# A change to a kernel

A Trainium2 kernel in Tile. Each change is traced through the code before it is run; then its result is given, and at the end why.

## The inputs

From the reference program:

~~~python
D_MODEL = 1024
BATCH = 1
SEQ = 256
DEPTH = 2
F32 = jnp.float32
CTX_LEN = 256
GRID_W = 64
N_EVEN = (DEPTH + 1) // 2
N_ODD = DEPTH // 2
N_MOD = 6
NORM_EPS = 1e-6
ML_HEADS = 4
ML_DH = 128
ML_W = ML_HEADS * ML_DH
ML_CHUNK = 64
AT_HEADS = 8
AT_KV = 2
AT_G = AT_HEADS // AT_KV
AT_DH = 64
AT_W = AT_HEADS * AT_DH
AT_KVW = AT_KV * AT_DH
Q_BLOCK = 128
ROPE_THETA = 10000.0
ROPE_NF = AT_DH // 4
EV_SPLITS = (ML_W, 2 * ML_W, 3 * ML_W, 4 * ML_W, 4 * ML_W + 4 * ML_HEADS,
             4 * ML_W + 4 * ML_HEADS + AT_W, 4 * ML_W + 4 * ML_HEADS + AT_W + AT_KVW)
EV_IN = 4 * ML_W + 4 * ML_HEADS + AT_W + 2 * AT_KVW
EV_MIX = ML_W + AT_W
S5_W = 512
S5_GSIZE = 16
S5_GROUPS = S5_W // S5_GSIZE
S5_N = 64
S5_CHUNK = 128
SSD_HEADS = 8
SSD_P = 64
SSD_W = SSD_HEADS * SSD_P
SSD_G = 2
SSD_N = 128
SSD_CONV = 3
SSD_CHUNK = 128
SSD_CONV_CH = SSD_W + 2 * SSD_G * SSD_N
OD_SPLITS = (S5_W, S5_W + SSD_W, S5_W + SSD_W + SSD_CONV_CH)
OD_MIX = S5_W + SSD_W
MOE_GROUPS = 4
~~~

The reference program's inputs, by name, type and shape:

~~~text
x: float32 [1, 256, 1024]
c: float32 [1, 1024]
ctx: float32 [1, 256, 1024]
c_ctx: float32 [1024]
ada_w: float32 [2, 1024, 6144]
ada_b: float32 [2, 6144]
norm_mix: float32 [2, 1024]
norm_ffn: float32 [2, 1024]
ev_w_in: float32 [1, 1024, 2832]
ev_w_out: float32 [1, 1024, 1024]
ml_gate_b: float32 [1, 16]
ml_norm: float32 [1, 512]
at_q_norm: float32 [1, 64]
at_k_norm: float32 [1, 64]
od_w_in: float32 [1, 1024, 2064]
od_w_out: float32 [1, 1024, 1024]
s5_a_re: float32 [1, 2, 32, 64]
s5_a_im: float32 [1, 2, 32, 64]
s5_log_dt: float32 [1, 2, 32]
s5_b_re: float32 [1, 2, 32, 64, 16]
s5_b_im: float32 [1, 2, 32, 64, 16]
s5_c_re: float32 [1, 2, 32, 16, 64]
s5_c_im: float32 [1, 2, 32, 16, 64]
s5_d: float32 [1, 512]
s5_glu_w: float32 [1, 512, 512]
s5_glu_b: float32 [1, 512]
ssd_conv_w: float32 [1, 3, 1024]
ssd_conv_b: float32 [1, 1024]
ssd_dt_bias: float32 [1, 2, 8]
ssd_a_log: float32 [1, 2, 8]
ssd_d: float32 [1, 8]
ssd_norm: float32 [1, 512]
moe_gr_w: float32 [2, 1024, 4]
moe_gr_b: float32 [2, 4]
moe_er_w: float32 [2, 1024, 16]
moe_er_b: float32 [2, 16]
moe_w_gate: float32 [2, 16, 1024, 512]
moe_w_up: float32 [2, 16, 1024, 512]
moe_w_down: float32 [2, 16, 512, 1024]
~~~

## The kernel

This version passes the check below. Parts that the changes do not touch are left out, as marked.

~~~python
import math
from itertools import chain
from contextlib import ExitStack, contextmanager
import concourse.bass as bass
import concourse.tile as tile
from concourse import mybir
from concourse._compat import with_exitstack
from concourse.bass import ds
F32 = mybir.dt.float32
F32R = mybir.dt.float32r
BF = mybir.dt.bfloat16
I32 = mybir.dt.int32
# ... lines 13 to 15 left out
AX = mybir.AxisListType
PSUM = bass.MemoryType.PSUM
DRAM = bass.MemoryType.DRAM
D = 1024
KD = 8
T = 512
NT = 4
EPS = 1e-6
NEG = -1.0e30
class Net:
    def __init__(self, ctx, tc, a):
        self.tc, self.nc, self.a = tc, tc.nc, a
        self.n, self.shsc, self.md, self.mcol, self.bgw, self.pools = 0, {}, {}, {}, iter(()), []
        ctx.enter_context(tc.manual_schedule(engines={mybir.EngineType.SP}))
        self.const = ctx.enter_context(tc.tile_pool(name="const", bufs=1))
        self.dr = ctx.enter_context(tc.tile_pool(name="dr", bufs=1, space=DRAM))
    @contextmanager
    def sub(self, name, **sb):
        with self.tc.tile_pool(name=name, bufs=1, reuse_waits="tile") as p:
            self.pools.append((p, sb))
            yield
            self.pools.pop()
    @contextmanager
    def phase(self, name, ps, **sb):
        with self.tc.tile_pool(name=name + "s", bufs=2, reuse_waits="tile") as self.sm, self.sub(name, **sb), \
                self.tc.tile_pool(name=name + "p", bufs=1, space=PSUM, reuse_waits="tile") as self.pp:
            self.npb = ps
            yield
    def nm(self, s):
        self.n += 1
        return f"{s}_{self.n}"
    def t(self, tag, shape, dt=F32):
        p, sb = next(x for x in reversed(self.pools) if tag in x[1])
        if isinstance(sb[tag], str):
# ... lines 50 to 55 stand in the diff
        (eng or self.nc.vector).tensor_sub(lo, src, hi.bitcast(F32))
    def mm3(self, p, x, y, first, last):
        mm = self.nc.tensor.matmul
        mm(p, x[0], y[0], start=first, stop=False)
        mm(p, x[0], y[1], start=False, stop=False)
        mm(p, x[1], y[0], start=False, stop=last)
    def rsqrt(self, out, v, scale=1.0):
# ... lines 63 to 68 left out
        for it in range(3):
# ... lines 70 to 73 left out
            nc.vector.scalar_tensor_tensor(zn, t, 3.0, z, op0=ALU.subtract, op1=ALU.mult)
            z, f = zn, f * -2.0
        nc.vector.tensor_scalar(out, z, scale / f, None, op0=ALU.mult)
    def setup(self):
        nc, c = self.nc, self.const
# ... lines 79 to 83 left out
        nc.gpsimd.iota(jp, pattern=[[1, 128]], base=0, channel_multiplier=-1,
                       allow_small_or_imprecise_dtypes=True)
        self.ident = c.tile([128, 128], F32, name="ident")
        nc.vector.tensor_scalar(self.ident, jp, 0.0, None, op0=ALU.is_equal)
# ... lines 88 to 90 left out
    def load_x(self):
        self.xs = [self.const.tile([128, 2, D], F32, name=self.nm("x"), tag="x", bufs=2) for _ in range(2)]
        return [self.nc.sync.dma_start(self.xs[g], self.a[nm][0].rearrange("(i p) f -> p i f", p=128))
                for g, nm in enumerate(("ctx", "x"))]
    def x(self, i):
        return self.xs[i // 2][:, i % 2, :]
    def ada_part(self, l, v):
# ... lines 98 to 100 left out
        for k in range(KD):
            for h in range(2):
                w = self.t("w", [128, D])
                nc.sync.dma_start(w, src[:, k, 2048 * v + D * h:2048 * v + D * h + D])
# ... lines 105 to 113 left out
    def ada_a(self, l):
        nc = self.nc
        cols = self.sm.tile([128, 3, KD], F32, name=self.nm("acol"), tag="acol", bufs=1)
        for i in range(2):
            nc.sync.dma_start(cols[:, i, :], self.a["ada_b"][l, i * D:(i + 1) * D].rearrange("(p k) -> p k", k=KD))
# ... lines 119 to 125 left out
        for b in range(4):
            if b % 2:
                nc.scalar.copy(rows[:, b * 128:(b + 1) * 128], p[:, b * 128:(b + 1) * 128])
            else:
                nc.vector.tensor_copy(rows[:, b * 128:(b + 1) * 128], p[:, b * 128:(b + 1) * 128])
            nc.tensor.transpose(ptv[:, b, :], rows[:, b * 128:(b + 1) * 128], self.ident)
        sh = self.const.tile([128, 2, KD], F32, name=self.nm("sh"), tag="shc", bufs=2)
        sc = self.const.tile([128, 2, KD], F32, name=self.nm("sc"), tag="scc", bufs=2)
        v4 = pt.rearrange("q (b j r) -> q j b r", b=4, j=4)
        for o, j, c in ((sc, 2, 1), (sh, 0, 0)):
# ... lines 136 to 138 left out
            if c:
                nc.vector.tensor_mul(sc, sc, cols[:, 2, None, :].to_broadcast([128, 2, KD]))
        self.shsc[l] = sh, sc
    def ada_b(self, l):
        nc = self.nc
        self.mcol[l] = self.const.tile([128, 2, 2, KD], F32, name=self.nm("mcol"), tag="mcol", bufs=2)
        md = self.md[l] = self.dr.tile([2, 4096], F32, name=self.nm("mod"))
        for b in range(2):
# ... lines 147 to 158 left out
            for q in range(4):
                nc.tensor.transpose(pt[:, q * 128:(q + 1) * 128], bias[:, q * 128:(q + 1) * 128], self.ident)
# ... lines 161 to 164 left out
            for r in range(2):
                nc.gpsimd.dma_start(md[r, b * 2048:(b + 1) * 2048].rearrange("(j f) -> j f", j=4), bias[r:r + 97:32, :])
            yield
    def bg(self, n=1000):
        for _ in range(n):
            with self.tc.high_priority():
# ... lines 171 to 176 left out
    def bcast(self, md, r, v, *hold):
        t = self.t("s4", [128, D])
        ap = md[r:r + 1, v * D:(v + 1) * D]
        self.after(self.nc.gpsimd.dma_start(t, ap.to_broadcast([128, D])), *hold)
        return t
    def rstd(self, tiles):
        nc = self.nc
        n = len(tiles)
        ss = self.sm.tile([128, n], F32, name=self.nm("ss"), tag="ss")
        for j, i in enumerate(tiles):
            scr = self.t("s2", [128, D], BF)
            nc.scalar.activation(scr, self.x(i), AF.Square, accum_out=ss[:, j:j + 1])
        v = self.sm.tile([128, n], F32, name=self.nm("vv"), tag="vv")
        nc.vector.tensor_scalar(v, ss, 1.0 / D, EPS, op0=ALU.mult, op1=ALU.add)
# ... lines 191 to 193 left out
    def xnT(self, out, chunked=False, mid=lambda: None):
        nc = self.nc
        rs = [self.rstd((i,)) for i in range(NT)]
        for g in range(2):
            xn = []
            for i in range(2):
                t = self.t("s4", [128, D])
                nc.vector.tensor_scalar(t, self.x(2 * g + i), rs[2 * g + i], None, op0=ALU.mult)
                xn.append(t.rearrange("q (d b) -> q b d", b=KD))
# ... lines 203 to 205 left out
                p = self.ps(tag=("ps", "a", "b")[kp % 3])
# ... lines 207 to 222 left out
    def h1T(self, out, xT, sh, sc, chunked=False):
# ... lines 224 to 234 left out
ML_H = 4
# ... lines 236 to 243 left out
class Even(Net):
# ... lines 245 to 261 left out
        self.rt = self.t("rt", [128, 2, 2, 2, 64])
# ... lines 263 to 288 left out
    def attn_prep(self, ax, i, qT, kT, va):
        nc = self.nc
        ss = self.sm.tile([128, 10], F32, name=self.nm("qss"), tag="qss")
# ... lines 292 to 300 left out
        kp = self.t("kp", [128, 128])
        for j, (c0, nh) in enumerate(((16, 8), (528, 2))):
            src = ax[:, c0:c0 + 64 * nh]
            dst = self.t("s2", [128, 512])[:, :64 * nh]
# ... lines 305 to 307 left out
            else:
                t = self.t("s2", [128, 512])[:, :64 * nh]
                s4 = src.rearrange("p (h r s f) -> p h r s f", r=2, s=2, f=16)
# ... lines 311 to 405 left out
    def mlstm(self, cols, nM, qT, kT, v1, hh):
        nc = self.nc
        ss = self.sm.tile([128, NT, ML_H], F32, name="mss", bufs=1)
        scr = self.t("scr", [128, 128])
        for h in range(ML_H):
            W = []
            for d in range(2):
# ... lines 413 to 432 left out
                W.append((w, offs, where))
            for sb in range(4):
# ... lines 435 to 437 left out
                for d in range(2):
                    w, offs, _ = W[d]
                    for _, a, b in e_pieces(d, sb):
                        n, off = (b - a) * 128, offs[sb, a]
                        nc.vector.tensor_mul(w[:, off:off + n], w[:, off:off + n], s[:, a * 128 - t0:b * 128 - t0])
            for tb in range(4):
                pn = self.ps([128, 2, 129], "b")
                for d in range(2):
                    w, _, where = W[d]
# ... lines 447 to 455 left out
                t = self.t("s2", [128, 128])
                nc.scalar.activation(t, pn[:, 0, 0:128], AF.Copy, scale=den[:, 2, 0:1])
                nc.vector.scalar_tensor_tensor(hh[:, tb, h, :], pn[:, 1, 0:128], den[:, 2, 1:2], t, op0=ALU.mult, op1=ALU.add)
                nc.scalar.activation(scr, hh[:, tb, h, :], AF.Square, accum_out=ss[:, tb, h:h + 1])
        def fin(mixM):
            v = self.sm.tile([128, NT, ML_H], F32, name="mv", bufs=1)
            nc.vector.tensor_scalar(v, ss, 1.0 / 128, EPS, op0=ALU.mult, op1=ALU.add)
            r = self.sm.tile([128, NT, ML_H], F32, name="mr", bufs=1)
            self.rsqrt(r, v)
            for tb in range(4):
                p = self.ps(tag="b")
                for h in range(ML_H):
                    nc.vector.tensor_scalar(hh[:, tb, h, :], hh[:, tb, h, :], r[:, tb, h:h + 1], None, op0=ALU.mult)
                    nc.tensor.transpose(p[:, h * 128:(h + 1) * 128], hh[:, tb, h, :], self.ident)
# ... lines 470 to 472 left out
    def even(self, hT, bg):
        nc, src = self.nc, self.a["ev_w_in"][0]
        bg = iter(bg)
        qTa, kv = (self.const.tile([128, n, T], F32, name=self.nm("x"), tag="x", bufs=2) for n in (4, 2))
        kTa, va = kv[:, 0, :], kv[:, 1, :].rearrange("p (i d) -> p i d", i=NT)
        gp = self.t("s2", [128, NT, 128])
        nc.gpsimd.memset(gp, 0.0)
        ax = [self.t("s4", [128, 784]) for _ in range(NT)]
        for j, (c0, c1) in enumerate(((0, 262), (262, 524), (524, 784))):
            w = self.in_w(src, 2048 + c0, 2048 + c1)
            for i in range(NT):
                p = self.ps([128, c1 - c0])
                self.nat(p, hT, w, i)
                if (i + j) % 2:
                    nc.scalar.copy(ax[i][:, c0:c1], p)
# ... lines 488 to 493 left out
        mlg = self.t("rt", [128, 512])
        nc.gpsimd.dma_start(mlg, self.a["ml_norm"].to_broadcast([128, 512]))
        mixA = [self.t("mA", [128, 4, T], F32R) for _ in range(2)]
# ... lines 497 to 500 left out
        for j, dst in enumerate((qT, kT)):
            for hp in range(2):
                w = self.in_w(src, 512 * j + 256 * hp, 512 * j + 256 * hp + 256)
                for h in range(2 * hp, 2 * hp + 2):
                    p = self.ps()
                    self.tra(p, hT, w, (h % 2) * 128)
                    if j:
                        nc.vector.tensor_scalar(dst[:, h, :], p, 128 ** -0.5, None, op0=ALU.mult)
                    else:
                        nc.scalar.copy(dst[:, h, :], p)
# ... lines 511 to 532 left out
        mixM = [self.t("hT", [128, 4, T], F32R) for _ in range(2)]
# ... lines 534 to 536 left out
    def out_proj0(self, mix):
# ... lines 538 to 540 left out
        ws = []
        for c, tags in enumerate((("wh", "wl"), ("wh", "wl"), ("hT", "hT"), ("m8", "m8"))):
            f = slice(256 * c, 256 * c + 256)
# ... lines 544 to 546 left out
            ws.append(self.split_w(loads, 256, tags, hold=(self.lastW, self.lastP)))
        def mm(p, i, c4):
            for k in range(KD):
                self.mm3(p, self.hk(mix, k, slice(i * 128, i * 128 + 128)), [z[:, k, :] for z in ws[c4]], k == 0, k == KD - 1)
        self.out_proj(mm, 0, range(NT), (self.lastP,))
    def out_proj(self, mm, l, tiles, hold):
        nc, g = self.nc, {}
        conds = sorted({0 if i < 2 else 1 for i in tiles})
        for r in conds:
            g[r] = self.bcast(self.md[l], r, 0, *hold)
        self.moe_prep(l, len(tiles), conds, hold)
        for j, i in enumerate(tiles):
            r = 0 if i < 2 else 1
            ss = self.sm.tile([128, 4], F32, name=self.nm("ss"), tag="ss")
            lg = self.ps([128, 20], "o")
            for c4 in range(4):
                c = slice(c4 * 256, c4 * 256 + 256)
                p = self.ps([128, 256], ("ps", "a")[c4 % 2])
                mm(p, i, c4)
                with self.tc.high_priority():
# ... lines 567 to 573 stand in the diff
            self.even_consts()
            first = self.ada_a(0)
            for _ in range(8):
                next(first)
            self.load_x()
            for _ in range(8):
                next(first)
            xT = [self.t("m8", [128, 4, T]) for _ in range(2)]
            self.xnT(xT)
            next(first, None)
            self.bgw = chain(self.ada_b(0), self.ada_a(1), self.ada_b(1))
            mix = self.even(self.h1T(self.h1_tiles(), xT, *self.shsc[0]), EVEN_BG)
# ... lines 586 to 601 left out
NE = 16
class Moe(Even):
    def moe_consts(self):
        nc, c = self.nc, self.const
        self.tri = c.tile([128, 128], BF, name="tri")
        nc.vector.tensor_scalar(self.tri, self.jp, 0.0, None, op0=ALU.is_gt)
# ... lines 608 to 614 stand in the diff
        nc.gpsimd.iota(self.irow, pattern=[[1, 4], [0, 16]], base=0, channel_multiplier=0, allow_small_or_imprecise_dtypes=True)
        self.w4 = c.tile([128, 4], F32, name="w4")
        nc.gpsimd.iota(self.w4, pattern=[[-1, 4]], base=4, channel_multiplier=0, allow_small_or_imprecise_dtypes=True)
    def first_max(self, v, nt):
        nc = self.nc
        m = self.sm.tile([128, nt], F32, name=self.nm("fm"), tag="fm", bufs=4)
        nc.vector.tensor_reduce(m, v, axis=AX.X, op=ALU.max)
        k = self.sm.tile([128, nt, 4], F32, name=self.nm("fk"), tag="fk")
        nc.vector.tensor_tensor(k, v, m[:, :, None].to_broadcast([128, nt, 4]), op=ALU.is_equal)
        nc.vector.tensor_mul(k, k, self.w4[:, None, :].to_broadcast([128, nt, 4]))
        km = self.sm.tile([128, nt], F32, name=self.nm("fn"), tag="fn")
        nc.vector.tensor_reduce(km, k, axis=AX.X, op=ALU.max)
        oh = self.sm.tile([128, nt, 4], F32, name=self.nm("foh"), tag="foh", bufs=3)
        nc.vector.tensor_tensor(oh, k, km[:, :, None].to_broadcast([128, nt, 4]), op=ALU.is_equal)
# ... lines 629 to 635 stand in the diff
        rb = self.sm.tile([128, 20], F32, name=self.nm("rb"), tag="rb", bufs=1)
        nc.sync.dma_start(rb[:, 0:4], self.a["moe_gr_b"][l:l + 1, :].to_broadcast([128, 4]))
        nc.sync.dma_start(rb[:, 4:20], self.a["moe_er_b"][l:l + 1, :].to_broadcast([128, 16]))
        cols = self.mcol[l]
        self.rwA, self.rcst, self.As = {}, {}, {}
        for c in conds:
# ... lines 642 to 646 left out
            self.rcst[c] = self.sm.tile([128, 20], F32, name=self.nm("rcst"), tag=f"rcst{c}", bufs=1)
            nc.vector.tensor_add(self.rcst[c], p, rb)
            t = self.t("m8", [128, 2, D])
            for v in (2, 1):
# ... lines 651 to 657 stand in the diff
        q = self.ps([128, 2, 128], "b")
        xT = self.t("s2", [128, 2, 128])
        for k in range(2):
            nc.tensor.transpose(q[:, k, :], x[:, chunk * 256 + k * 128:chunk * 256 + k * 128 + 128], self.ident)
        nc.vector.tensor_copy(xT, q)
        for k in range(2):
            kk = 2 * chunk + k
            nc.tensor.matmul(p, xT[:, k, :], self.rwA[c][:, kk, :], start=(kk == 0), stop=(kk == KD - 1))
        if chunk < 3:
            return
        v = self.sm.tile([128, 2], F32, name=self.nm("vv"), tag="vv")
        nc.vector.tensor_reduce(v[:, 0:1], ss, axis=AX.X, op=ALU.add)
        nc.vector.tensor_scalar(v[:, 1:2], v[:, 0:1], 1.0 / D, EPS, op0=ALU.mult, op1=ALU.add)
# ... lines 671 to 681 stand in the diff
        ge = sm.tile([128, nt, 4], F32, name=self.nm("ge"), tag="ge")
        nc.vector.tensor_sub(ge, lg[:, :, 0:4], bc(gm[:, :, None], 128, nt, 4))
        nc.scalar.activation(ge, ge, AF.Exp)
        gs = sm.tile([128, 2, nt], F32, name=self.nm("gs"), tag="gs")
        nc.vector.tensor_reduce(gs[:, 0, :], ge, axis=AX.X, op=ALU.add)
        pr = sm.tile([128, nt, 4, 4], F32, name=self.nm("pr"), tag="pr")
        nc.vector.tensor_mul(pr, lg[:, :, 4:20].rearrange("p n (g i) -> p n g i", g=4), bc(ohg[:, :, :, None], 128, nt, 4, 4))
        e1 = sm.tile([128, nt, 4], F32, name=self.nm("e1"), tag="e1")
        nc.vector.tensor_reduce(e1, pr.rearrange("p n g i -> p n i g"), axis=AX.X, op=ALU.add)
# ... lines 691 to 694 left out
        w = self.const.tile([128, 2, nt], F32, name=self.nm("wj"), tag="wj", bufs=1)
        ex = sm.tile([128, nt], F32, name=self.nm("ex"), tag="ex")
        nc.vector.tensor_sub(ex, m2, m1)
        nc.scalar.activation(ex, ex, AF.Exp)
# ... lines 699 to 705 stand in the diff
                                 bc(oh[:, :, None, :], 128, nt, 4, 4))
            OH.append(o)
        sel = sm.tile([128, nt, 16], BF, name=self.nm("sel"), tag="sel")
        nc.vector.tensor_add(sel, OH[0], OH[1])
        pr_ = self.ps([128, nt + 1, 16], "tr")
        for i in range(nt + 1):
            for j in range(min(i, nt)):
# ... lines 713 to 734 stand in the diff
        for j in range(2):
            for i in range(nt):
                o = sm.tile([128, C], BF, name=self.nm("oh"), tag="ohs", bufs=4)
                nc.vector.tensor_scalar(o, self.slot[:, :C], self.rank[j][:, i:i + 1], float(-C * rnd), op0=ALU.subtract, op1=ALU.is_equal)
                nc.tensor.matmul(p, o, self.V[j][:, i, :], start=(j == 0 and i == 0), stop=(j == 1 and i == nt - 1))
# ... lines 740 to 753 left out
    def expert_w(self, l, e, eng=None):
        nc, a = self.nc, self.a
        eng = eng or nc.sync
        gu = [[self.t("w", [128, 4, 512]) for _ in range(2)] for _ in range(2)]
        wd = [self.t("w", [128, 2, D]) for _ in range(2)]
        for h in range(2):
            for t, nm in zip(gu, ("moe_w_gate", "moe_w_up")):
                eng.dma_start(t[h], a[nm][l, ds(e, 1)].rearrange("o (p h k) f -> p (o h) k f", h=2, k=4)[:, h])
        for h in range(2):
            eng.dma_start(wd[h], a["moe_w_down"][l, ds(e, 1)].rearrange("o (h p k) f -> (o h) p k f", h=2, k=2)[h])
        return (lambda k: gu[0][k // 4][:, k % 4, :], lambda k: gu[1][k // 4][:, k % 4, :], lambda h, k: wd[h][:, k, :])
    def gather(self, gi, C):
        nc = self.nc
        xg = self.t("xg", [C, D])
        nc.gpsimd.indirect_dma_start(out=xg, out_offset=None, in_=self.h2d[:, :],
                                     in_offset=bass.IndirectOffsetOnAxis(ap=gi, axis=0))
        xv = xg.rearrange("q (d b) -> q b d", b=KD)
        xT = self.t("xT", [128, KD, C])
        for q in range(2):
            p = self.ps([128, 4, C], "x")
            for k in range(4):
                nc.tensor.transpose(p[:, k, :], xv[:, 4 * q + k, :], self.ident[:C, :C])
            if q:
                nc.scalar.copy(xT[:, 4:8, :], p)
            else:
                nc.vector.tensor_copy(xT[:, 0:4, :], p)
        return xT
    def expert_up(self, xT, ws, C):
        nc = self.nc
        wg, wu, _ = ws
        P = self.ps(tag="gu")
        Q = self.ps([128, 256], "gu") if C > 64 else None
        for k in range(KD):
            for j in range(4):
                nc.tensor.matmul(P[32 * j:32 * j + 32, :], xT[:, k, 32 * (j % 2):32 * (j % 2) + 32], (wg, wu)[j // 2](k),
                                 start=(k == 0), stop=(k == KD - 1))
            for j in range(4 if C > 64 else 0):
                nc.tensor.matmul(Q[32 * j:32 * j + 32, :], xT[:, k, 64:96], (wg, wu)[j // 2](k)[:, (j % 2) * 256:(j % 2) * 256 + 256],
                                 start=(k == 0), stop=(k == KD - 1))
        act = []
        for p, n in ((P, 512), (Q, 256))[:1 + (C > 64)]:
            s = self.t("s2", [64, 512])[:, :n]
            nc.scalar.activation(s, p[0:64, :], AF.Silu)
            nc.vector.tensor_mul(s, s, p[64:128, :])
            act.append(s)
        return act
    def expert_down(self, act, ws, si, C):
        nc, wd = self.nc, ws[2]
        tr = self.ps([128, 384], "tr")
        n1 = 384 if C > 64 else 256
        for n in range(4):
            h, kk = divmod(n, 2)
            nc.tensor.transpose(tr[:, n * 64:n * 64 + 64], act[0][:, h * 256 + kk:(h + 1) * 256:2], self.ident[0:64, 0:64])
        for kk in range(2 if C > 64 else 0):
            nc.tensor.transpose(tr[:, 256 + kk * 64:320 + kk * 64], act[1][:, kk::2], self.ident[0:64, 0:64])
        aT = self.t("aT", [128, 384])
        nc.vector.tensor_copy(aT[:, :n1], tr[:, :n1])
        O = self.ps(tag="o")
        O2 = self.ps([128, 256], "o") if C > 64 else None
        for n in range(4):
            h, kk = divmod(n, 2)
            for j in range(4):
                hf, b = divmod(j, 2)
                nc.tensor.matmul(O[32 * j:32 * j + 32, :], aT[:, n * 64 + 32 * b:n * 64 + 32 * b + 32], wd(h, kk)[:, hf * 512:hf * 512 + 512],
                                 start=(n == 0), stop=(n == 3))
            o = 256 + kk * 64 + 32 * h
            for c in range(4 if C > 64 else 0):
                nc.tensor.matmul(O2[32 * c:32 * c + 32, :], aT[:, o:o + 32], wd(h, kk)[:, c * 256:c * 256 + 256],
                                 start=(n == 0), stop=(n == 3))
        y = self.t("y2", [128, 512])
        nc.scalar.copy(y, O)
# ... lines 825 to 829 left out
    def scatter(self, y, idx, n):
        rows = self.yd.rearrange("t (c f) -> (t c) f", f=n)
        st = self.nc.gpsimd.indirect_dma_start(out=rows, out_offset=bass.IndirectOffsetOnAxis(ap=idx, axis=0), in_=y, in_offset=None,
# ... lines 833 to 835 left out
        self.scats.append(st)
    def overflow(self, l, nt, C, ci):
        nc = self.nc
        rounds = range(1, -(-nt * 128 // C))
# ... lines 840 to 845 stand in the diff
                gi, si = self.slots(nt, C, r, "o")
                nc.gpsimd.dma_start(gt[:, r - 1, :].rearrange("e c -> c e"), gi)
                for b in range(g):
                    nc.gpsimd.dma_start(st[:, r - 1, :, b].rearrange("e p -> p e"), si[:, b, :])
            with self.tc.For_i(0, NE) as e:
                ws = self.expert_w(l, e)
                gi = self.sm.tile([C, R], I32, name=self.nm("ogi"), tag="ogi", bufs=1)
                nc.gpsimd.dma_start(gi, gt[ds(e, 1)].rearrange("o r c -> c (o r)"))
                si = self.sm.tile([128, R, g], I32, name=self.nm("osi"), tag="osi", bufs=1)
                nc.gpsimd.dma_start(si, st[ds(e, 1)].rearrange("o r p b -> p (o r) b"))
                for r in range(R):
# ... lines 857 to 868 stand in the diff
        xT = [self.gather(gi[:, 0:1], C)]
        ws[1] = self.expert_w(l, 1, nc.scalar)
        xT.append(self.gather(gi[:, 1:2], C))
        act = None
        for e in range(NE + 1):
            if e < NE:
                if e + 2 < NE:
                    with self.tc.high_priority(offset=600):
                        xT.append(self.gather(gi[:, e + 2:e + 3], C))
                if e not in ws:
                    ws[e] = self.expert_w(l, e)
            if e:
                self.expert_down(act, ws[e - 1], [si[:, b, e - 1:e] for b in range(2)], C)
            if e < NE:
                act = self.expert_up(xT[e], ws[e], C)
            next(beside, None)
        self.overflow(l, nt, C, ci)
        self.wj = w
    def combine(self, l, tiles, tags):
        nc, g, w = self.nc, {}, self.wj
        for j, i in enumerate(tiles):
            r = 0 if i < 2 else 1
            if r not in g:
                g[r] = self.t("s4", [128, D])
                nc.sync.dma_start(g[r], self.md[l][r:r + 1, 3 * D:4 * D].to_broadcast([128, D]))
            y = self.t(tags[j], [128, 2, D])
            nc.sync.dma_start(y, self.yd[j * 256:(j + 1) * 256, :].rearrange("(p j) f -> p j f", j=2))
            nc.scalar.activation(y[:, 0, :], y[:, 0, :], AF.Copy, scale=w[:, 0, j:j + 1])
            nc.vector.scalar_tensor_tensor(y[:, 0, :], y[:, 1, :], w[:, 1, j:j + 1], y[:, 0, :], op0=ALU.mult, op1=ALU.add)
            nc.vector.tensor_mul(y[:, 0, :], y[:, 0, :], g[r])
            nc.vector.tensor_add(self.x(i), self.x(i), y[:, 0, :])
    def moe0(self):
# ... lines 901 to 910 stand in the diff
class Odd(Moe):
    def sm_t(self, shape, tag, dt=F32, bufs=1):
        return self.sm.tile(list(shape), dt, name=self.nm(tag), tag=tag, bufs=bufs)
    def exp_acc(self, out, x):
# ... lines 915 to 919 left out
        nc.vector.tensor_scalar(t[1], t[1], 12582912.0, None, op0=ALU.subtract)
# ... lines 921 to 941 left out
    def sincos(self, s, c, th):
        nc, sh = self.nc, list(th.shape)
        k, r, q = (self.sm_t(sh, f"sc{i}") for i in range(3))
        nc.vector.tensor_scalar(k, th, 1.0 / (2 * PI), 12582912.0, op0=ALU.mult, op1=ALU.add)
        nc.vector.tensor_scalar(k, k, 12582912.0, None, op0=ALU.subtract)
# ... lines 947 to 956 left out
    def cmul(self, o, a, b, t, eng=None):
        e, t = eng or (self.nc.vector,) * 2, (t * 2)[:2] if isinstance(t, list) else [t, t]
# ... lines 959 to 964 left out
    def odd_loads(self):
        nc, a = self.nc, self.a
        self.br = self.t("cy", [128, 2, 32, 16])
        for j, nm in enumerate(("s5_b_re", "s5_b_im")):
# ... lines 969 to 973 left out
        for j, nm in enumerate(("s5_a_re", "s5_a_im")):
# ... lines 975 to 980 left out
    def s5_params(self):
        nc, raw, br, ld = self.nc, self.raw, self.br, self.ld
        p = self.ps([128, 2, 32], "tr")
        for j in range(2):
            nc.tensor.transpose(p[:, j, :], raw[:, j, :], self.ident[:32, :32])
# ... lines 986 to 1023 left out
        tt = self.t("cy", [128, 32, 16])
# ... lines 1025 to 1038 left out
    def s5_v(self, d):
        V = [self.t("v", [128, 16, 8, 16]) for _ in range(2)]
        tmp = self.t("cy", [128, 16, 8, 16])
        pb = []
        for r in range(2):
# ... lines 1044 to 1046 left out
            pb.append(v[:, :, :, None].to_broadcast([128, 16, 8, 16]))
        b = [self.bb[:, r, d * 16:(d + 1) * 16, None, :].to_broadcast([128, 16, 8, 16]) for r in range(2)]
        self.cmul(V, pb, b, tmp)
        return V
    def s5_min(self, V, tags):
# ... lines 1052 to 1066 left out
        p = self.ps([128, 128], "tr")
# ... lines 1068 to 1091 left out
                p = self.ps([128, 240], "ps")
# ... lines 1093 to 1140 left out
        for hf in range(2):
# ... lines 1142 to 1224 left out
        for hf in range(2):
# ... lines 1226 to 1261 left out
        p = self.ps([128, 8, 4], "tr")
# ... lines 1263 to 1290 left out
    def ssd_dt(self, hT, R):
# ... lines 1292 to 1294 left out
        wd = self.t("wh", [128, KD, 128], F32R)
# ... lines 1296 to 1302 left out
        dr = self.t("s2", [32, 512])
# ... lines 1304 to 1359 left out
    def ssd_in(self, hT, R):
# ... lines 1361 to 1395 left out
        for i in range(2):
# ... lines 1397 to 1399 left out
            nc.scalar.copy(z[:, i, :], p)
    def ssd(self, R, mix):
        nc = self.nc
        xs, Bn, dt = R["xs"], R["B"], R["dt"]
        H = {}
        sts = self.t("xsT", [128, 2, 2, 512])
        for d in range(2):
            order = (0, 1, 2) if d == 0 else (1, 0, 3)
            st = sts[:, d]
            for n, i in enumerate(order):
                xw = self.t("s2", [128, 512])
                nc.vector.tensor_mul(xw.rearrange("p (h e) -> p h e", h=8), xs[:, i, :].rearrange("p (h e) -> p h e", h=8),
# ... lines 1412 to 1417 left out
                if n == 0:
                    nc.scalar.copy(o, p)
                else:
                    q = st[:, 0, :]
                    t = self.t("s2", [128, 512])
# ... lines 1423 to 1426 left out
        ss = self.sm_t([128, 2], "sss", bufs=1)
        ys = []
        for i in range(2):
# ... lines 1430 to 1437 left out
            for h in range(SH):
                nc.tensor.matmul(py[:, h * 64:(h + 1) * 64], L[:, h, :], xs[:, 2 + i, h * 64:(h + 1) * 64], start=True, stop=True)
            y = self.t("s2", [128, 512])
            nc.gpsimd.tensor_mul(y.rearrange("p (h e) -> p h e", h=8), xs[:, 2 + i, :].rearrange("p (h e) -> p h e", h=8),
                                 self.sdk[:, :, None].to_broadcast([128, 8, 64]))
            nc.vector.tensor_add(y, y, py)
            for d in range(2):
# ... lines 1445 to 1448 left out
                t = self.t("s2", [128, 512])
# ... lines 1450 to 1453 left out
            scr = self.t("s2", [128, 512])
            nc.scalar.activation(scr, y, AF.Square, accum_out=ss[:, i:i + 1])
            v, r = self.sm_t([128, 1], "sv"), self.sm_t([128, 1], "sr")
            nc.vector.tensor_scalar(v, ss[:, i:i + 1], 1.0 / 512, EPS, op0=ALU.mult, op1=ALU.add)
# ... lines 1458 to 1460 left out
            for k in range(4):
                self.lastS = nc.tensor.transpose(p[:, k * 128:(k + 1) * 128], y[:, k * 128:(k + 1) * 128], self.ident)
            nc.scalar.copy(mix[:, :, i * 128:(i + 1) * 128], p.rearrange("p (k t) -> p k t", k=4))
# ... lines 1464 to 1473 left out
    def odd_tables(self):
# ... lines 1475 to 1483 left out
        for d in range(2):
            self.sV.append(self.s5_v(d))
            yield
    def layer1(self):
        nc = self.nc
        self.cad = self.dr.tile([4, 128, 2048], F32, name="cad")
        self.ed = self.dr.tile([16, 8, 4, 240], F32, name="ed")
        with self.phase("O", dict(ps=3, a=2, b=2, o=1), xs=1, s2=5, s4=2, nz=1, sng=1, scr=1, oc=1, LL=1, xsT=1, acsb=1):
            xT = self.t("xs", [128, KD, T])
            with self.sub("O0", ca=4, ct=1, cu=1, y=1, E="xsT"):
                ctn = self.t("s2", [128, 2, 16, 16])
# ... lines 1495 to 1497 left out
                self.combine(0, range(NT), ("xsT", "nz", "acsb", "y"))
                xT = [xT[:, 0:4], xT[:, 4:8]]
                self.xnT(xT, True, lambda: self.s5_intra(ca, ctn))
            with self.sub("OA", hT=4, w=2, zT="s4"):
                with self.sub("O1", wh=2, wl=1):
                    hT = self.h1_tiles()
                    w = self.u_w(0)
                    self.h1T(hT, xT, *self.shsc[1], True)
                    self.odd_consts()
                    self.ssd_loads()
                    xs = self.t("xs", [128, 2, 2, 2 * SEGS, 16])
                    U = self.s5_u(hT, w)
                with self.sub("O2", wh=3, wl=3, sct=2):
                    R = {}
                    self.ssd_dt(hT, R)
                    for d in range(2):
                        self.s5_x(d, mi[d], U, xs[:, d])
                    self.ssd_in(hT, R)
                    self.s5_scan(xs)
                    mixS = self.t("acsb", [128, 4, 256])
                    self.ssd(R, mixS)
            with self.sub("OC", ca=4, mt=2, mix5=1, gl=1, gT=1, wp="bc", wr=2, m8="ca"):
# ... lines 1520 to 1523 left out
                self.s5_glu(self.s5_y(U, xs, ca, mt), gw, mix5)
                self.out_proj1((mix5, mixS), wo)
    def out_w1(self):
        nc, wo = self.nc, self.a["od_w_out"][0]
        ws = []
        for c in range(4):
            w, f = self.t("v", [128, KD, 256]), slice(256 * c, 256 * c + 256)
# ... lines 1531 to 1533 left out
            ws.append(w)
        return ws
    def out_proj1(self, mix, ws):
        def mm(p, i, c4):
            for k in range(KD):
                self.nc.tensor.matmul(p, mix[k // 4][:, k % 4, i * 128 - 256:i * 128 - 128], ws[c4][:, k, :], start=(k == 0), stop=(k == KD - 1))
        self.out_proj(mm, 1, (2, 3), (self.lastY,))
@with_exitstack
def trunk_kernel(ctx: ExitStack, tc: tile.TileContext, a, out):
    net = Odd(ctx, tc, a)
    net.setup()
    net.moe_consts()
    net.layer0()
# ... lines 1547 to 1554 stand in the diff
        "s5_d", "s5_glu_w", "s5_glu_b",
        "ssd_conv_w", "ssd_conv_b", "ssd_dt_bias", "ssd_a_log", "ssd_d", "ssd_norm",
        "moe_gr_w", "moe_gr_b", "moe_er_w", "moe_er_b", "moe_w_gate", "moe_w_up", "moe_w_down"]
def kernel(**inputs):
    import numpy as np
# ... lines 1560 to 1567 left out
    out = nc.dram_tensor("out_0_dram", (1, 256, D), F32, kind="ExternalOutput").ap()
# ... lines 1569 to 1572 left out
~~~

## The check

Each version is built for the chip and then run in the instruction-level simulator with its race detector on. The run must end, and the outputs must be finite and agree with the reference within bounds. A version can fail by a data race, a semaphore race, a deadlock, NaN or inf, wrong values, a read of memory that it has not written, or a refusal by the build. The simulator fills memory that was never written with NaN and refuses most reads of bytes that still belong to an earlier tile. Tile gives a tile its slot at its first write; tiles of one tag take their slots in the order in which the code first writes them, while other ready work may be reordered; a deadlock over slots is found when the kernel is built.

## Change 1, to the kernel above

~~~diff
--- before.py
+++ after.py
@@ -50,6 +50,8 @@
             return self.t(sb[tag], shape, dt)
         return p.tile(list(shape), dt, name=self.nm(tag), tag=tag, bufs=sb[tag])
     def ps(self, shape=(128, 512), tag="ps", dt=F32):
+        if isinstance(self.npb[tag], str):
+            tag = self.npb[tag]
         return self.pp.tile(list(shape), dt, name=self.nm("ps"), tag=tag, bufs=self.npb[tag])
     def split(self, hi, lo, src, eng=None):
         self.nc.scalar.copy(hi, src)
@@ -567,7 +569,7 @@
                     t = self.t("s2", [128, 256])
                     nc.vector.tensor_mul(t, p, g[r][:, c])
                     nc.vector.tensor_add(self.x(i)[:, c], self.x(i)[:, c], t)
-                    self.moe_norm(j, i, c4, ss, lg)
+                    self.moe_norm(l, j, i, c4, ss, lg)
     def layer0(self):
         with self.phase("E", dict(ps=2, a=2, b=2, o=1, d=1), w=5, wh=2, wl=2, mA=2, m8=4, og=4, hT=4, s2=6, s4=4, nM=2, ab=1, ag=1, gateb=1, idr=1, kp=1,
                         mk=1, rt=1, scr=1):
@@ -608,7 +610,7 @@
         self.ones = c.tile([128, 128], BF, name="ones")
         nc.gpsimd.memset(self.ones, 1.0)
         self.slot = c.tile([128, 96], F32, name="slot")
-        nc.gpsimd.iota(self.slot, pattern=[[1, 96]], base=0, channel_multiplier=0, allow_small_or_imprecise_dtypes=True)
+        nc.gpsimd.iota(self.slot, pattern=[[1, 96]], base=1, channel_multiplier=0, allow_small_or_imprecise_dtypes=True)
         self.pcol = c.tile([128, 2], F32, name="pcol")
         nc.gpsimd.iota(self.pcol, pattern=[[1, 2]], base=1, channel_multiplier=2, allow_small_or_imprecise_dtypes=True)
         self.irow = c.tile([128, 4, 16], F32, name="irow")
@@ -629,7 +631,10 @@
         return oh, m
     def moe_prep(self, l, nt, conds, hold):
         nc = self.nc
-        self.h2d = self.dr.tile([nt * 128, D], F32, name=self.nm("h2d"))
+        if l == 0:
+            self.h2d = self.dr.tile([nt * 128, D], F32, name=self.nm("h2d"))
+        else:
+            self.hN = self.const.tile([128, nt, D], F32, name=self.nm("x"), tag="x", bufs=2)
         rw = self.sm.tile([128, KD, 20], F32, name=self.nm("rw"), tag="rw", bufs=1)
         nc.sync.dma_start(rw[:, :, 0:4], self.a["moe_gr_w"][l].rearrange("(k p) e -> p k e", k=KD))
         nc.sync.dma_start(rw[:, :, 4:20], self.a["moe_er_w"][l].rearrange("(k p) e -> p k e", k=KD))
@@ -651,7 +656,7 @@
                 self.after(nc.sync.dma_start(t[:, 2 - v, :], self.md[l][c:c + 1, v * D:(v + 1) * D].to_broadcast([128, D])), *hold)
             self.As[c] = t[:, 0, :], t[:, 1, :]
         self.lg = self.const.tile([128, nt, 20], F32, name=self.nm("lg"), tag="lg", bufs=1)
-    def moe_norm(self, j, i, chunk, ss, p):
+    def moe_norm(self, l, j, i, chunk, ss, p):
         nc, x, c = self.nc, self.x(i), (0 if i < 2 else 1)
         scr = self.t("scr", [128, 256], BF)
         nc.scalar.activation(scr, x[:, chunk * 256:chunk * 256 + 256], AF.Square, accum_out=ss[:, chunk:chunk + 1])
@@ -671,11 +676,12 @@
         r = self.sm.tile([128, 1], F32, name=self.nm("rstd"), tag="rstd1")
         self.rsqrt(r, v[:, 1:2])
         nc.vector.scalar_tensor_tensor(self.lg[:, j, :], p, r, self.rcst[c], op0=ALU.mult, op1=ALU.add)
-        h = self.t("s4", [128, D])
+        h = self.t("s4", [128, D]) if l == 0 else self.hN[:, j, :]
         nc.vector.scalar_tensor_tensor(h, x, r, self.As[c][0], op0=ALU.mult, op1=ALU.mult)
         nc.vector.tensor_add(h, h, self.As[c][1])
-        nc.gpsimd.dma_start(self.h2d[j * 128:(j + 1) * 128, :], h)
-    def route(self, lg, nt, C):
+        if l == 0:
+            nc.gpsimd.dma_start(self.h2d[j * 128:(j + 1) * 128, :], h)
+    def route(self, lg, nt):
         nc, sm = self.nc, self.sm
         bc = lambda ap, *s: ap.to_broadcast(list(s))
         ohg, gm = self.first_max(lg[:, :, 0:4], nt)
@@ -699,7 +705,7 @@
         nc.vector.scalar_tensor_tensor(gs[:, 1, :], ex, 1.0, gs[:, 0, :], op0=ALU.add, op1=ALU.mult)
         nc.vector.reciprocal(w[:, 0, :], gs[:, 1, :])
         nc.vector.tensor_mul(w[:, 1, :], w[:, 0, :], ex)
-        OH = []
+        self.OH = OH = []
         for oh in (oh1, oh2):
             o = sm.tile([128, nt, 16], F32, name=self.nm("OH"), tag="OH")
             nc.vector.tensor_mul(o.rearrange("p n (g i) -> p n g i", g=4), bc(ohg[:, :, :, None], 128, nt, 4, 4),
@@ -713,22 +719,27 @@
                 nc.tensor.matmul(pr_[:, i, :], self.ones, sel[:, j, :], start=(j == 0), stop=(i == nt and j == nt - 1))
             if i < nt:
                 nc.tensor.matmul(pr_[:, i, :], self.tri, sel[:, i, :], start=(i == 0), stop=True)
-        self.V, self.rank = [], []
-        for j in range(2):
-            t = sm.tile([128, nt, 16], F32, name=self.nm("rt"), tag="rtmp")
-            nc.vector.tensor_mul(t, OH[j], pr_[:, 0:nt, :])
-            rk = sm.tile([128, nt], F32, name=self.nm("rk"), tag="rk")
-            nc.vector.tensor_reduce(rk, t, axis=AX.X, op=ALU.add)
-            V = sm.tile([128, nt, 32], BF, name=self.nm("V"), tag="V")
-            nc.vector.tensor_scalar(V[:, :, 0:16], OH[j], self.pcol[:, j:j + 1], None, op0=ALU.mult)
-            nc.vector.tensor_mul(V[:, :, 16:32], OH[j], self.irow[:, 0:nt, :])
-            self.V.append(V)
-            self.rank.append(rk)
+        self.R1 = sm.tile([128, nt, 16], F32, name=self.nm("R1"), tag="R1", bufs=1)
+        nc.vector.scalar_tensor_tensor(self.R1, pr_[:, 0:nt, :], 1.0, sel, op0=ALU.add, op1=ALU.mult)
         cm = sm.tile([128, 2], F32, name=self.nm("cm"), tag="cm")
         nc.vector.tensor_reduce(cm[:, 0:1], pr_[:, nt, :], axis=AX.X, op=ALU.max)
         ci = sm.tile([128, 1], I32, name=self.nm("ci"), tag="ci", bufs=1)
         nc.vector.tensor_copy(ci, cm[:, 0:1])
         return w, ci
+    def ranks(self, nt, V=True):
+        nc, sm = self.nc, self.sm
+        self.V, self.rank = [], []
+        for j in range(2):
+            t = sm.tile([128, nt, 16], F32, name=self.nm("rt"), tag="rtmp")
+            nc.vector.tensor_mul(t, self.OH[j], self.R1)
+            rk = sm.tile([128, nt], F32, name=self.nm("rk"), tag="rk")
+            nc.vector.tensor_reduce(rk, t, axis=AX.X, op=ALU.add)
+            self.rank.append(rk)
+            if V:
+                v = sm.tile([128, nt, 32], BF, name=self.nm("V"), tag="V")
+                nc.vector.tensor_scalar(v[:, :, 0:16], self.OH[j], self.pcol[:, j:j + 1], None, op0=ALU.mult)
+                nc.vector.tensor_mul(v[:, :, 16:32], self.OH[j], self.irow[:, 0:nt, :])
+                self.V.append(v)
     def slots(self, nt, C, rnd, tag=""):
         nc, sm = self.nc, self.sm
         p = self.ps([C, 32], "tr")
@@ -840,6 +851,8 @@
         R, g = len(rounds), 1 + (C > 64)
         cnt = nc.values_load(ci[0:1, 0:1], min_val=0, max_val=nt * 128)
         with self.tc.If(cnt > C):
+            if l:
+                self.to_dram(nt)
             gt = self.dr.tile([NE, R, C], I32, name=self.nm("gt"))
             st = self.dr.tile([NE, R, 128, g], I32, name=self.nm("st"))
             for r in rounds:
@@ -857,12 +870,25 @@
                     xT = self.gather(gi[:, r:r + 1], C)
                     self.scats = []
                     self.expert_down(self.expert_up(xT, ws, C), ws, [si[:, r, b:b + 1] for b in range(g)], C)
+            if l:
+                self.combine(l, (2, 3), ("cy", "cy"))
         self.scats = []
+    def to_dram(self, nt):
+        nc = self.nc
+        self.ranks(nt)
+        self.h2d = self.dr.tile([nt * 128, D], F32, name=self.nm("h2d"))
+        self.yd = self.dr.tile([2 * nt * 128, D], F32, name=self.nm("yd"))
+        z = self.t("cy", [128, 2, D])
+        nc.gpsimd.memset(z, 0.0)
+        for j in range(nt):
+            nc.sync.dma_start(self.h2d[j * 128:(j + 1) * 128, :], self.hN[:, j, :])
+            nc.sync.dma_start(self.yd[j * 256:(j + 1) * 256, :].rearrange("(p j) f -> p j f", j=2), z)
     def moe(self, l, tiles, beside=iter(())):
         nc, nt = self.nc, len(tiles)
         C = 96 if nt == 4 else 64
         ws = {0: self.expert_w(l, 0)}
-        w, ci = self.route(self.lg, nt, C)
+        w, ci = self.route(self.lg, nt)
+        self.ranks(nt)
         gi, si = self.slots(nt, C, 0)
         self.yd = self.dr.tile([2 * nt * 128, D], F32, name=self.nm("yd"))
         self.scats = []
@@ -901,10 +927,104 @@
         with self.phase("M0", dict(x=1, gu=4, tr=1, o=2), w=10, xg=3, xT=2, s2=4, aT=2, y2=2, y1=2, cy=2, raw=1, ctr=1):
             self.odd_loads()
             self.moe(0, range(NT), self.odd_tables())
-    def moe1(self):
-        with self.phase("M1", dict(x=1, gu=3, tr=2, o=2), w=15, xg=3, xT=3, s2=4, aT=2, y2=3, cy=2, s4=1):
-            self.moe(1, (2, 3))
-            self.combine(1, (2, 3), ("cy", "cy"))
+    def slot_cols(self, nt, w):
+        nc, sm = self.nc, self.sm
+        self.ranks(nt, False)
+        p = self.ps([128, 2, 16], "o")
+        for j in range(2):
+            for i in range(nt):
+                o = sm.tile([128, 2, 64], F32, name=self.nm("oh"), tag="ohc")
+                nc.vector.tensor_scalar(o, self.slot[:, None, 0:64].to_broadcast([128, 2, 64]), self.rank[j][:, i:i + 1], None, op0=ALU.is_equal)
+                v = sm.tile([128, 2, 16], F32, name=self.nm("vc"), tag="vc")
+                nc.vector.tensor_scalar(v[:, 0, :], self.OH[j][:, i, :], self.tok1[:, i:i + 1], None, op0=ALU.mult)
+                nc.vector.tensor_scalar(v[:, 1, :], self.OH[j][:, i, :], w[:, j, i:i + 1], None, op0=ALU.mult)
+                nc.tensor.matmul(p, o, v, start=(j == 0 and i == 0), stop=(j == 1 and i == nt - 1))
+        sc = sm.tile([128, 2, 16], F32, name=self.nm("scol"), tag="scol", bufs=1)
+        nc.vector.tensor_copy(sc, p)
+        return sc
+    def pick(self, e0, n, nt):
+        nc = self.nc
+        S = []
+        for j in range(nt):
+            o = self.t("S", [128, 4, 64])
+            nc.vector.tensor_tensor(o[:, :n], self.slot[:, None, 0:64].to_broadcast([128, n, 64]),
+                                    self.R1[:, j, e0:e0 + n, None].to_broadcast([128, n, 64]), op=ALU.is_equal)
+            S.append(o[:, :n].rearrange("p e s -> p (e s)"))
+        xT = self.t("xT", [128, KD, 256])
+        hv = [self.hN[:, j, :].rearrange("q (d b) -> q b d", b=KD) for j in range(nt)]
+        for kp in range(KD // 2):
+            p = self.ps([128, 2, 256], "x")
+            for kk in range(2):
+                for j in range(nt):
+                    nc.tensor.matmul(p[:, kk, :64 * n], hv[j][:, 2 * kp + kk, :], S[j], start=(j == 0), stop=(j == nt - 1))
+            o = xT[:, 2 * kp:2 * kp + 2, :64 * n]
+            if kp % 2:
+                nc.scalar.copy(o, p[:, :, :64 * n])
+            else:
+                nc.vector.tensor_copy(o, p[:, :, :64 * n])
+        return [xT[:, :, 64 * i:64 * i + 64] for i in range(n)]
+    def expert_out(self, act, ws, e, sc, acc, first, last):
+        nc, wd = self.nc, ws[2]
+        dst = self.t("D", [128, 256], F32R)
+        nc.vector.tensor_scalar(dst, self.trow, sc[:, 0, e:e + 1], None, op0=ALU.is_equal)
+        tr = self.ps([128, 256], "o")
+        for n in range(4):
+            h, kk = divmod(n, 2)
+            nc.tensor.transpose(tr[:, n * 64:n * 64 + 64], act[0][:, h * 256 + kk:(h + 1) * 256:2], self.ident[0:64, 0:64])
+        aT = self.t("aT", [128, 256])
+        nc.vector.tensor_copy(aT, tr)
+        O = self.ps(tag="o")
+        for n in range(4):
+            h, kk = divmod(n, 2)
+            for j in range(4):
+                hf, b = divmod(j, 2)
+                nc.tensor.matmul(O[32 * j:32 * j + 32, :], aT[:, n * 64 + 32 * b:n * 64 + 32 * b + 32], wd(h, kk)[:, hf * 512:hf * 512 + 512],
+                                 start=(n == 0), stop=(n == 3))
+        y = [self.t(t, [128, 512], F32R) for t in ("yh", "yl")]
+        nc.scalar.activation(y[0], O, AF.Copy, scale=sc[:, 1, e:e + 1])
+        nc.vector.scalar_tensor_tensor(y[1], O, sc[:, 1, e:e + 1], y[0].bitcast(F32), op0=ALU.mult, op1=ALU.subtract)
+        for j in range(len(acc)):
+            for z in range(2):
+                for hf in range(2):
+                    h = slice(64 * hf, 64 * hf + 64)
+                    nc.tensor.matmul(acc[j][hf], dst[h, j * 128:(j + 1) * 128], y[z][h, :], start=(first and z == 0), stop=(last and z == 1))
+    def moe1(self, out):
+        nc, nt, C = self.nc, 2, 64
+        with self.phase("M1", dict(gu=2, x=1, o=1, acc=4, tr="o"), xT=2, S=4, s2=3, aT=2, yh=2, yl=2, D=2, tr=1, s4=1, y2="yh", xg="w", cy="w"), \
+                self.sub("M1w", w=17):
+            ws = {0: self.expert_w(1, 0)}
+            g = self.t("s4", [128, D])
+            nc.sync.dma_start(g, self.md[1][1:2, 3 * D:4 * D].to_broadcast([128, D]))
+            self.trow = self.t("tr", [128, 256])
+            nc.gpsimd.iota(self.trow, pattern=[[1, 256]], base=1, channel_multiplier=0, allow_small_or_imprecise_dtypes=True)
+            self.tok1 = self.sm.tile([128, 2], F32, name="tok1", bufs=1)
+            nc.gpsimd.iota(self.tok1, pattern=[[128, 2]], base=1, channel_multiplier=1, allow_small_or_imprecise_dtypes=True)
+            self.wj, ci = self.route(self.lg, nt)
+            xT = self.pick(0, 1, nt)
+            sc = self.slot_cols(nt, self.wj)
+            xT += self.pick(1, 3, nt)
+            acc = [[self.ps(tag="acc") for _ in range(2)] for _ in range(nt)]
+            act = None
+            for e in range(NE + 1):
+                if e < NE:
+                    if e % 4 == 1 and e + 3 < NE:
+                        with self.tc.high_priority(offset=300):
+                            xT += self.pick(e + 3, 4, nt)
+                    if e not in ws:
+                        ws[e] = self.expert_w(1, e)
+                if e:
+                    self.expert_out(act, ws[e - 1], e - 1, sc, acc, e == 1, e == NE)
+                if e < NE:
+                    act = self.expert_up(xT[e], ws[e], C)
+            self.overflow(1, nt, C, ci)
+            for j in range(nt):
+                for hf in range(2):
+                    f = slice(512 * hf, 512 * hf + 512)
+                    t = self.t("s2", [128, 512])
+                    nc.vector.tensor_mul(t, acc[j][hf], g[:, f])
+                    x = self.x(2 + j)[:, f]
+                    (nc.gpsimd if hf else nc.vector).tensor_add(x, x, t)
+                nc.sync.dma_start(out[j * 128:(j + 1) * 128, :], self.x(2 + j))
 SH = 8
 PI = math.pi
 SEGS = 32
@@ -1547,8 +1667,7 @@
     with net.sub("bg", bc=1, v=4, pw=1, lam=1, cw=1, aneg=1):
         net.moe0()
         net.layer1()
-    net.moe1()
-    tc.nc.sync.dma_start(out[0].rearrange("(i p) f -> p i f", p=128), net.xs[1])
+    net.moe1(out[0])
 _INS = ["x", "c", "ctx", "c_ctx", "ada_w", "ada_b", "norm_mix", "norm_ffn",
         "ev_w_in", "ev_w_out", "ml_gate_b", "ml_norm", "at_q_norm", "at_k_norm",
         "od_w_in", "od_w_out", "s5_a_re", "s5_a_im", "s5_log_dt", "s5_b_re", "s5_b_im", "s5_c_re", "s5_c_im",
~~~

### Trace

1. The hunks, in order.
- `ps`: a string value in `npb` aliases one PSUM tag to another.
- `out_proj`: passes `l` to `moe_norm`.
- `moe_consts`: `slot` counts from 1.
- `moe_prep`: layer 1 takes `hN`, `[128, 2, 1024]`, from `const` tag `x`, `bufs=2`.
- `moe_norm`: layer 1 writes `h` into `hN`; no store to `h2d`.
- `route`: keeps `OH`, writes `R1`; rank and V code moves to `ranks`.
- `overflow`: for `l=1`, `to_dram` and `combine` run inside the `If`.
- `to_dram`: new `h2d`, `yd`; zero tile `z`, tag `cy`.
- `moe`: calls `ranks` after `route`.
- `slot_cols`, `pick`, `expert_out`: new; tags `S`, `xT`, `D`, `aT`, `yh`, `yl`; PSUM `o`, `x`.
- `moe1`: PSUM gu=2, x=1, o=1, acc=4, tr aliased to `o`; `w=17`; output stored per tile.
- `trunk_kernel`: final DMA removed; the stores in `moe1` replace it.

2. Rank shift. `R1 = (pr_ + 1) * sel`, so a selected token has rank 1, 2, and so on. `slot` is now 1..96. In `slots`, `slot - rank == -C*rnd` is unchanged, since both sides rose by 1. `OH[j] * R1` picks the one selected expert, where `sel` is 1. `R1` reads one PSUM input, `pr_`, and `sel` from SBUF, which is legal. Layer 0 sees the same one-hots.

3. Slot for `hN`. Tag `x` has two slots. In `even`, `qTa, kv` also take tag `x`, so `xs[0]` and `xs[1]` cannot both be held then. `self.xs` is set only in `load_x` among the printed lines; a second load after `even` would stand in lines left out. In layer 1 `xs[1]` lives to the end. `xs[0]` (tiles 0, 1) is last read in `combine` and `xnT` at the start of `layer1`; `out_proj1` runs tiles `(2, 3)` only. `hN` is first written in `moe_norm` at `chunk == 3`, long after. It takes the slot of `xs[0]`, 8 KiB in an 8 KiB slot. Both `j = 0, 1` are written in full before `pick`.

4. PSUM count: gu 2 + x 1 + o 1 + acc 4 = 8 banks. Tag `x` is `[128, 2, 256]` fp32, 2 KiB. Tag `o` is at most `[128, 512]`. It fits exactly.

5. One slot for `o`. Order: `pr_` in `route`, read by `R1` and `cm`; then `p` in `slot_cols`, copied to `sc`; then per expert `tr`, copied to `aT`; then `O`, read into `y[0]`, `y[1]`. Each tile's readers need no later `o` tile. `expert_up` with C=64 takes only `P`. No slot cycle appears. `OH` (two tiles, two slots) and `R1` stay live; `rk` from the first `ranks` is released after `slot_cols`. `xT=2`: `pick(0,1)`, `pick(1,3)`, then at e=1 `pick(4,4)` reuses the first slot, whose last reader is `expert_up(xT[0])` at e=0. At e=5 `pick(8,4)` follows readers e=1..3; at e=9 `pick(12,4)` follows e=4..7. e=13 fails `16 < 16`. Sixteen entries result.

6. `pick` accumulation. Order in one bank: kk=0 j=0 start, j=1; kk=1 j=0 start, j=1. The Trainium skill, PSUM — Partial Sum Buffer, states that a starting matmul clears the written-bits of the bank, not the data. Group kk=0 is finished before kk=1 starts, so its data stays. For n=1 only columns `:64` are written and only those are copied; `xT[:, :, 0:64]` is the only part read. `hv` uses `q (d b) -> q b d`, the layout of `gather`, so feature `8d+k` meets weight row `p*8+k`.

7. `slot_cols`. `o` is `[128, 2, 64]`, 128 stationary columns, so partitions 0..63 and 64..127 both hold slot s. `v` is 32 moving columns. `tok1 = 1 + p + 128*i`. `sc[:, 0, e]` is token+1, or 0 for an empty slot; `trow` starts at 1, so an empty slot matches nothing and has weight 0. In `O`, partition `32j` with `hf, b = divmod(j, 2)` is `64*hf + 32*b`, matching `sc`.

8. The `acc` matmuls. `dst[h]` and `y[z][h]` start at partition 0 for hf=0 and 64 for hf=1, so these are different row tiles. Do they meet in one bank? `acc[j][hf]` are four live tiles, so hf=0 and hf=1 write different banks, and each bank is only ever written from one row tile. Start at e=0, z=0; stop at e=15, z=1; no other group starts in these banks. Operands are both `F32R`, written by Vector and Scalar as in `split`; `dst` holds 0 and 1, exact. `y[0]` on Scalar and `y[1]` on Vector both read bank `O`, but `y[1]` reads `y[0]`, which orders them.

9. SBUF, KiB per partition. `w` 17×8 = 136; `xT` 16; `S` 4; `s2` 6; `aT` 2×1.5 = 3 (`expert_down` in the `If` asks `[128, 384]`); `yh`, `yl` 8; `D` 2; `tr` 1; `s4` 4. Sum 180. `const` adds `x` 16, `ident`, `jp`, `tri`, `ones`, `slot`, `irow` about 2.1, and small tags about 1. `sm` adds a few KiB: `ohc` 1, `ohs` 0.5, `vc`, `V`, `OH`, `rtmp`, `pr` about 1.3. That is near 203 against about 208 usable, per the Trainium skill, SBUF — State Buffer. The old M1 pool: 120 + 12 + 6 + 8 + 3 + 6 + 16 + 4 = 175, so growth is about 5 KiB plus about 1.3 in `sm`. Constant tiles in lines left out prevent an exact total. Aliases resolve: `xg="w"` in the outer pool calls `t("w")`, found in the inner `M1w`.

10. The `If` body is built on every run. Slots: `combine` takes `g[1]` from tag `s4`, with `s4=1`. The outer `g`, also `s4`, is loaded at the top of `moe1` and last read after `overflow`: `nc.vector.tensor_mul(t, acc[j][hf], g[:, f])`. The inner tile is first written inside the `If` by `nc.sync.dma_start(g[r], ...)`. Is a second slot available? `bufs=sb[tag]` is 1. The inner write needs the outer `g` released; that release depends on four multiplies that stand after the `If`. The block is scheduled as a unit, so those multiplies cannot move inside it. Can they move ahead of it? The multiplies read only `acc` and `g` and write `s2` tiles, but tiles of one tag are first written in code order, and `expert_up` inside the `If` writes `s2` tiles earlier in the code than these four `t`. The multiplies therefore follow the `If`, and the `If` cannot finish without the slot. Delaying the outer load does not help: it is first in the order of tag `s4`. This is a cycle over slots.

11. Remaining places in the `If`. Tag `w` has 17 slots for `z`, six weights, `xg` and two `y`. PSUM uses `o`, `x`, `gu` while `acc` stays live; 8 banks suffice. Zeroed `yd` makes `combine` add only overflow rows, and `x` is then updated again outside. The final stores cover `out[0:128]` and `out[128:256]`.

12. Weighing. Steps 2 to 8 close. Space is tight but probably fits. The `s4` cycle of step 10 holds on every schedule and whether or not the branch is taken, since the build traces the body. A deadlock found at build is expected, with a space refusal second.

Verdict before the run: it deadlocks (chance of passing: 14 in 100).

### Result

The version deadlocked.

~~~text
DeadlockException: Deadlock detected!
Tile s4_2186_12544 (needed by I-12164, BassTileConditionalBlock from kernel.py::853) is waiting for a slot of tag 's4' of pool 'M1' (bufs=1); all of that tag's slots are held by s4_1814_10533.
If the tiles on a line above must be live at the same time, raise bufs= for their tag or give some of them another tag.
  line 1688, in kernel: with tile.TileContext(nc) as tc:
~~~

## Trying a fix

Step 10 found this: `s4_1814_10533` is likely the gate row `g` of `moe1`, and `s4_2186_12544` the copy that `combine` asks for inside the `If`. A repair must drop that request; both rows hold `self.md[1][1:2, 3 * D:4 * D]`, so reuse costs no space.

~~~diff
--- before.py
+++ after.py
@@ -872,5 +872,5 @@
                     self.expert_down(self.expert_up(xT, ws, C), ws, [si[:, r, b:b + 1] for b in range(g)], C)
             if l:
-                self.combine(l, (2, 3), ("cy", "cy"))
+                self.combine(l, (2, 3), ("cy", "cy"), {1: self.g1})
         self.scats = []
     def to_dram(self, nt):
@@ -911,6 +911,6 @@
         self.overflow(l, nt, C, ci)
         self.wj = w
-    def combine(self, l, tiles, tags):
-        nc, g, w = self.nc, {}, self.wj
+    def combine(self, l, tiles, tags, gates=()):
+        nc, g, w = self.nc, dict(gates), self.wj
         for j, i in enumerate(tiles):
             r = 0 if i < 2 else 1
@@ -994,5 +994,5 @@
                 self.sub("M1w", w=17):
             ws = {0: self.expert_w(1, 0)}
-            g = self.t("s4", [128, D])
+            g = self.g1 = self.t("s4", [128, D])
             nc.sync.dma_start(g, self.md[1][1:2, 3 * D:4 * D].to_broadcast([128, D]))
             self.trow = self.t("tr", [128, 256])
~~~

With key 1 present, `combine` allocates no `s4` tile for tiles 2 and 3, so that tag has one tile in the phase and the cycle is gone. The call for layer 0 still starts from an empty dict. SBUF does not grow. In the `If`, tag `w` needs 12 tiles at most against 17 slots. The remaining risk is a later fault in the new code, which the build never reached: values or ordering. Chance of passing: 70 in 100.

The patched version passed the check.

The run confirms that the `s4` deadlock is gone and the body builds in the space; the patched version was not run on a chip. It does not show whether `cnt > C` held. The patch cures the fault, adds no order beyond the wait of the block for the load of `g`, and gives up no part of the change. The try's "must drop that request" is too strict: by the message, a second `s4` slot or another tag for the inner row would also end the cycle, if the space allowed it. In the forecast, "which the build never reached" is too wide: the build had already traced `combine`, and the ordering stopped at the block.

## Why change 1 failed

The message itself gives the rule: tiles of a tag that must be live together need more `bufs` or another tag. The old kernel also had `s4=1` in M1, but there `combine` ran after `moe`, and with tiles `(2, 3)` only `r = 1` occurs, so the phase made a single `s4` tile.

On a chip. The build stops while the instructions are being ordered, so no program exists and nothing reaches a chip.

The trace in hindsight. The forecast before the run was right: step 10 decided the case. The message reports the tag, the single slot, the waiting block and the tile that holds the slot. In `M1` the code asks for only two `s4` tiles, so these are `g` and the row of `combine`; that the readers of `g` stay behind the block is read from the code. Steps 3 and 9 rested on left-out lines (a reload of `self.xs`, constant tiles). The patched version keeps the same pools, PSUM tags and `hN`, so its pass settles the space doubt of step 9 and the slot for `hN` in step 3 for the check.

To carry over. When a helper that allocates its own tile is moved into a conditional block, list each tag it takes and check whether tiles of that tag, written before the block and read after it, leave too few slots for the helper. It is a deadlock when those later reads cannot be ordered ahead of the block, as here, where the order of the `s2` tiles keeps the multiplies behind it.
